# A change to a kernel

A Trainium2 kernel in raw Bass. Each change is traced through the code before it is run; then its result is given, and at the end why.

## The inputs

From the reference program:

~~~python
D_MODEL = 2048
BATCH = 1
SEQ = 256
DEPTH = 1
MLA_HEADS = 8
MLA_Q_RANK = 768
MLA_KV_RANK = 512
MLA_NOPE = 128
MLA_ROPE = 64
MLA_V = 128
ROPE_THETA = 10000.0
Q_BLOCK = 128
NSA_HEADS = 8
NSA_GROUPS = 2
NSA_HPG = NSA_HEADS // NSA_GROUPS
NSA_DK = 192
NSA_DV = 128
CMP_LEN = 32
CMP_STRIDE = 16
CMP_HIDDEN = 256
SLC_LEN = 64
SLC_TOPN = 16
WINDOW = 512
N_BRANCH = 3
NSA_Q_BLOCK = 64
REL_BUCKETS = 32
REL_MAX_DIST = 128
D_FF = 5632
EPS = 1e-6
MIX_WIDTH = MLA_HEADS * MLA_V + NSA_HEADS * NSA_DV
IN_SPLITS = (
    MLA_Q_RANK,
    MLA_KV_RANK,
    MLA_ROPE,
    NSA_HEADS * NSA_DK,
    N_BRANCH * NSA_GROUPS * NSA_DK,
    N_BRANCH * NSA_GROUPS * NSA_DV,
    NSA_HEADS * N_BRANCH,
)
D_IN = sum(IN_SPLITS)
kernel_name = 'hybrid_mla_nsa_macaron_adaln'
_drawn_inputs = setup_inputs
def setup_inputs(seed: int = 0) -> dict:
    key = jax.random.key(seed)
    keys = iter(jax.random.split(key, 40))
    L, D = DEPTH, D_MODEL
    def nrm(shape, s=1.0):
        return jax.random.normal(next(keys), shape, jnp.float32) * s
    def w(shape, fan_in, s=1.0):
        return nrm(shape, s * fan_in ** -0.5)
    def gain(shape):
        return 1.0 + nrm(shape, 0.02)
    return {
        'x': nrm((BATCH, SEQ, D)),
        'c': nrm((BATCH, D)),
        'w_ada': w((L, D, 9 * D), D, 0.5),
        'b_ada': nrm((L, 9 * D), 0.02),
        'norm_ffn1': gain((L, D)),
        'w1_gate': w((L, D, D_FF), D),
        'w1_up': w((L, D, D_FF), D),
        'w1_down': w((L, D_FF, D), D_FF),
        'norm_mix': gain((L, D)),
        'w_in': w((L, D, D_IN), D),
        'mla_q_norm': gain((L, MLA_Q_RANK)),
        'w_uq': w((L, MLA_Q_RANK, MLA_HEADS * (MLA_NOPE + MLA_ROPE)), MLA_Q_RANK),
        'mla_kv_norm': gain((L, MLA_KV_RANK)),
        'w_ukv': w((L, MLA_KV_RANK, MLA_HEADS * (MLA_NOPE + MLA_V)), MLA_KV_RANK),
        'pe_cmp_k': nrm((L, CMP_LEN, NSA_DK), 0.1),
        'w_cmp_k1': w((L, CMP_LEN * NSA_DK, CMP_HIDDEN), CMP_LEN * NSA_DK),
        'w_cmp_k2': w((L, CMP_HIDDEN, NSA_DK), CMP_HIDDEN),
        'pe_cmp_v': nrm((L, CMP_LEN, NSA_DV), 0.1),
        'w_cmp_v1': w((L, CMP_LEN * NSA_DV, CMP_HIDDEN), CMP_LEN * NSA_DV),
        'w_cmp_v2': w((L, CMP_HIDDEN, NSA_DV), CMP_HIDDEN),
        'rel_bias': nrm((REL_BUCKETS, NSA_HEADS), 0.1),
        'w_out': w((L, MIX_WIDTH, D), MIX_WIDTH),
        'norm_ffn2': gain((L, D)),
        'w2_gate': w((L, D, D_FF), D),
        'w2_up': w((L, D, D_FF), D),
        'w2_down': w((L, D_FF, D), D_FF),
        'norm_final': gain((D,)),
    }
def setup_inputs(seed=0):
    import zlib
    import numpy as np
    out = dict(_drawn_inputs(seed))
    spreads = {}
    factors = {'b_ada': 3.779,
     'norm_ffn1': 8.0,
     'norm_mix': 8.0,
     'mla_q_norm': 8.0,
     'mla_kv_norm': 8.0,
     'pe_cmp_k': 8.0,
     'w_cmp_k1': 3.644,
     'w_cmp_k2': 3.633,
     'pe_cmp_v': 40.092,
     'rel_bias': 24.502,
     'norm_ffn2': 23.001,
     'norm_final': 8.504}
    for name, (base, spread) in spreads.items():
        noise = np.random.default_rng([zlib.crc32(name.encode()), seed]).standard_normal(out[name].shape)
        drawn = base * np.exp(spread * noise) if base else spread * noise
        out[name] = __import__('jax').numpy.asarray(drawn.astype(out[name].dtype))
    for name, factor in factors.items():
        out[name] = (out[name] * factor).astype(out[name].dtype)
    return out
~~~

## The kernel

This version passes the check below. Parts that the changes do not touch are left out, as marked.

~~~python
from contextlib import ExitStack
import numpy as np
import concourse.bass as bass
from concourse import mybir
P = 128
F32 = mybir.dt.float32
F32R = mybir.dt.float32r
ALU = mybir.AluOpType
ACT = mybir.ActivationFunctionType
AX = mybir.AxisListType
D, SEQ, FF = 2048, 256, 5632
TT = SEQ // P
KD = D // P
KF = FF // P
CW = 512
Q_RANK, KV_RANK, ROPE, NOPE, VD = 768, 512, 64, 128, 128
HEADS = 8
DK = NOPE + ROPE
GROUPS, HPG = 2, 4
CMP_LEN, CMP_STRIDE, CMP_HID = 32, 16, 256
N_CMP = (SEQ - CMP_LEN) // CMP_STRIDE + 1
BUCKETS, MAX_DIST = 32, 128
EPS = 1e-6
# ... lines 24 to 33 left out
RING = 4
# ... lines 35 to 55 left out
        return min(range(RING), key=lambda s: last[s])
# ... lines 57 to 87 left out
    before, steps, uses, last, step = {}, {}, [0, 0], [None, None], 0
# ... lines 89 to 153 left out
    both = np.stack([np.cos(ang), np.sin(ang)], 1).astype(np.float32)
    return np.ascontiguousarray(both.reshape(TT, P, 2, ROPE // 2).transpose(1, 0, 2, 3))
def decoder_layer(nc, x, c, w_ada, b_ada, norm_ffn1, w1_gate, w1_up, w1_down, norm_mix, w_in,
# ... lines 157 to 164 left out
    def tiles(w):
# ... lines 166 to 173 left out
    with ExitStack() as ctx:
        def sb(name, shape, dt=F32, within=ctx):
            return within.enter_context(nc.sbuf_tensor(name, shape, dt))
        def sem(name):
            return ctx.enter_context(nc.semaphore(name))
        ident = sb("ident", [P, P])
        ones = sb("ones", [P, P])
# ... lines 181 to 186 left out
        VROWS = {"ffn1": 0, "mix": 16, "ffn2": 32, "q": 48, "kv": 54, "c": 58}
# ... lines 188 to 190 left out
        scale_cols = sb("scale_cols", [P, KD])
        stat = sb("stat", [P, 6, 4])
        norm_tmp = sb("norm_tmp", [P, 2, CW])
# ... lines 194 to 204 left out
        with ExitStack() as s:
            hT_hi = sb("hT_hi", [P, KD, SEQ], F32R, within=s)
            hT_lo = sb("hT_lo", [P, KD, SEQ], F32R, within=s)
# ... lines 208 to 210 left out
        with ExitStack() as s:
# ... lines 212 to 216 left out
            bias = sb("bias_toeplitz", [P, HEADS + 1, SEQ], within=s)
# ... lines 218 to 225 left out
        with ExitStack() as s:
            diag_r = sb("diag_rstd", [P, TT, P], within=s)
# ... lines 228 to 261 left out
        rstd_b = sb("rstd_b", [P, SEQ])
# ... lines 263 to 284 left out
        ps = ctx.enter_context(nc.psum_tensor("ps", [P, 8, CW], F32))
        T_BANK, ADA_BANK, MISC_BANK = 4, 6, 7
        raw_landed = [sem(f"raw_landed{s}") for s in range(RING)]
        hi_done, lo_done, mm_done = sem("hi_done"), sem("lo_done"), sem("mm_done")
        ada_landed = [sem(f"ada_landed{s}") for s in range(RING)]
        b_landed = [sem(f"b_landed{s}") for s in range(2)]
        acc_step = sem("acc_step")
        acc_turned, mod_done = sem("acc_turned"), sem("mod_done")
        const_landed, x_landed, rel_landed = sem("const_landed"), sem("x_landed"), sem("rel_landed")
        rel_set, rel_rep_set = sem("rel_set"), sem("rel_rep_set")
        ones_set, rows_set = sem("ones_set"), sem("rows_set")
        v_turned, v_done, silu_c_done = sem("v_turned"), sem("v_done"), sem("silu_c_done")
        rev_mm, rev_done, rev_stored = sem("rev_mm"), sem("rev_done"), sem("rev_stored")
        dve_step, pool_step = sem("dve_step"), sem("pool_step")
        gu = [{n: sem(f"{n}{f}") for n in ("silu_done", "prod_done", "prod_turned", "actT_hi_done",
                                          "actT_lo_done")} for f in range(2)]
        to_rstd, to_T = ("squares", "mean", "root", "xn_done", "tmp_done"), ("turned", "T_hi_done", "T_lo_done")
        nrm = {n: {m: sem(f"{m}_{n}") for m in to_rstd + to_T} for n in ("ffn1", "mix", "ffn2", "mla")}
        nrm["o"] = {m: sem(f"{m}_o") for m in to_T}
        nrm["final"] = {m: sem(f"{m}_final") for m in to_rstd[0:3]}
        gat = {n: sem(n) for n in ("gate_turned", "row_done", "row_stored", "gate_landed")}
        res = {n: {m: sem(f"{m}_{n}") for m in ("bank_read", "x_added")} for n in ("dn0", "wout", "dn1")}
        copied = {n: sem(f"copied_{n}") for n in ("win", "uq", "ukv")}
        A = {n: sem(n) for n in ("bias_landed", "kr_turned", "kr_copied",
# ... lines 309 to 316 left out
        final_done_act = sem("final_done_act")
        final_rstd_done = sem("final_rstd_done")
        final_done, final_b_landed, stored = sem("final_done"), sem("final_b_landed"), sem("stored")
        NORM_OF = {"gu0": "ffn1", "win": "mix", "gu1": "ffn2", "wout": "o"}
        ada_after = {"gu0": 4, "dn0": 4, "win": 0, "gu1": 4}
        NBANKS = {"ffn1": 1, "mix": 4, "ffn2": 2, "mla": 2, "o": 3}
        BY_TILE, HALF_BASE = {"mix": 4, "ffn2": 2}, {"mix": 0, "ffn2": 2 * 4}
        ROW_BANK = (MISC_BANK, T_BANK + 1)
        LAST_CW, SKEW = D // CW - 1, 3
        ACT_PIECES = [(1, 1), (1, 2)]
# ... lines 327 to 333 stand in the diff
        def half_count(n, t, r):
            return HALF_BASE[n] + t * BY_TILE[n] + r + 1
        def rounds(n, r):
            return r + 1 - BY_TILE.get(n, 0)
        rstd_mm, rstd_b_done, shifted = sem("rstd_mm"), sem("rstd_b_done"), sem("shifted")
        def shift_col(n, k):
            c = SHIFT_OF[n] * KD + k
            return mod_cols[:, c:c + 1]
        cw_landed = [sem(f"cw_landed{s}") for s in range(CMP_RING)]
        K_BANK, V_BANK, HID_BANK = 7, 3, 7
        half_used = sem("half_used")
        half_landed = [sem(f"half_landed{s}") for s in range(RING)]
        def ada_use(q, p):
            return 2 * (q - START_CHUNKS) + p // RING + 1
        tile_done = sem("tile_done")
        TILE_BASE, n_units = {}, 0
        for stage in ("dn0", "win", "wout", "dn1"):
# ... lines 351 to 364 left out
        def _(sp):
            def load(U, j, src, width=CW):
# ... lines 367 to 370 left out
                sp.dma_start(dst, src).then_inc(raw_landed[U.slot(j)], 16)
# ... lines 372 to 442 left out
            sp.wait_ge(mm_done, Unit("dn0", D // CW - 1).done(KF // 2 - 1))
            sp.dma_start(w2k[:, :, :], tiles(w_cmp_k2[0])).then_inc(A["cmp_w_landed"], 16)
            sp.dma_start(w2v[:, :, :], tiles(w_cmp_v2[0])).then_inc(A["cmp_w_landed"], 16)
            k1 = w_cmp_k1[0].rearrange("(l d) n -> d l n", d=DK)
            v1 = w_cmp_v1[0].rearrange("(l d) n -> d l n", d=VD)
            for p in range(CMP_FIRST, STAGES["win"][0]):
                U = Unit("win", p)
                for j in range(STAGES["win"][1]):
                    rows_of(w_in_t, LAST_W if WIN_ORDER[p] == STAGES["win"][0] - 1 else CW)(U, j)
                    for m in cmp_load_after((p - CMP_FIRST) * STAGES["win"][1] + j):
# ... lines 453 to 455 left out
                        rows, src = [(P, k1[0:P]), (ROPE, k1[P:DK]), (P, v1)][m // 8]
                        sp.dma_start(cw_ring[0:rows, slot * 2 * CW:(slot + 1) * 2 * CW].rearrange("p (l n) -> p l n", l=4),
                                     src[:, l0:l0 + 4, :]).then_inc(cw_landed[slot], 16)
# ... lines 459 to 503 left out
        def _(pool):
            pool.memset(b_row[:, :, :], 0.0).then_inc(rows_set, 1)
            pool.memset(silu_pad[:, :, :], 0.0).then_inc(rows_set, 1)
            pool.memset(ones[:, :], 1.0).then_inc(ones_set, 1)
# ... lines 508 to 512 left out
            def rotate(t1, t2, cos, sin, tmp):
                nonlocal n_step
                for o, a, b in ((0, t1, cos), (1, t2, sin), (2, t1, sin), (3, t2, cos)):
                    pool.tensor_tensor(tmp[o], a, b, ALU.mult).then_inc(pool_step, 1)
                n_step += 4
                pool.wait_ge(pool_step, n_step)
                pool.tensor_tensor(t1, tmp[0], tmp[1], ALU.subtract).then_inc(pool_step, 1)
                pool.tensor_tensor(t2, tmp[2], tmp[3], ALU.add).then_inc(pool_step, 1)
# ... lines 521 to 529 left out
            pool.wait_ge(mm_done, Unit("dn0", D // CW - 1).done(KF // 2 - 1))
# ... lines 531 to 561 left out
        def _(pe):
# ... lines 563 to 602 left out
            def turn_norm(n, r, src):
                nb = NBANKS[n]
                if n in BY_TILE and nb <= r < nb + BY_TILE[n]:
                    pe.wait_ge(half_tmp, half_count(n, 1, r - nb))
                elif r >= nb:
                    pe.wait_ge(nrm[n]["T_lo_done" if n == "o" else "tmp_done"], rounds(n, r - nb))
                if n == "o" and r < HEADS // 2:
                    pe.wait_ge(A["o_done"], 2 * (NSA + 2 * r + 2))
                elif n == "o":
                    pe.wait_ge(A["cmp_o"], 2 * r + 2)
                for kk in range(2):
                    for t in range(TT):
                        dst = ps[:, t_bank(n, r), (kk * TT + t) * P:(kk * TT + t + 1) * P]
                        mm = pe.transpose(dst, src(2 * r + kk, t), ident[:, :])
                mm.then_inc(nrm[n]["turned"], 1)
            def x_tile(k, t):
                return x_sb[:, t, k * P:(k + 1) * P]
            def spread_rstd(n, bank):
                pe.wait_ge(nrm[n]["xn_done"], 1)
# ... lines 622 to 631 stand in the diff
                    mm = three(ps[:, bank, :], T[0][:, k + kk, t * P:(t + 1) * P], T[1][:, k + kk, t * P:(t + 1) * P],
                               w_hi[:, s, kk * CW:(kk + 1) * CW], w_lo[:, s, kk * CW:(kk + 1) * CW],
                               first and kk == 0, last and kk == 1)
                return mm
            def last_panels(U, T, beside=None):
                L = STAGES[U.stage][1]
                for t in range(TT):
                    for j in range(L - SKEW, L):
# ... lines 640 to 644 left out
                        elif beside is not None:
# ... lines 646 to 648 left out
                        elif j == L - 1:
                            mm.then_inc(tile_done, 1)
            def first_panels(n, U, per, bank, ready, more):
                for t in range(TT):
                    for j in range(RING):
                        if j % per == 0:
                            pe.wait_ge(half_lo, half_count(n, t, j // per))
                        if t == 0:
                            pe.wait_ge(lo_done, U.done(j))
                        ready(j, t)
                        mm = tile_products(U, j, (hT_hi, hT_lo), j // per * 2, t, bank(j) + t, j < per, False)
# ... lines 660 to 667 stand in the diff
                    turn_norm(n, ahead, src)
            def turn_products(f, U):
                pe.wait_ge(gu[f]["prod_done"], U.at(lambda u: 2 * u + 2))
                for b in range(2):
                    for kk in range(2):
                        for t in range(TT):
                            mm = pe.transpose(ps[:, T_BANK + b, (kk * TT + t) * P:(kk * TT + t + 1) * P],
                                              act_sg[:, t, (2 * b + kk) * P:(2 * b + kk + 1) * P], ident[:, :])
                    mm.then_inc(gu[f]["prod_turned"], 1)
            def gate_up_unit(f, U, fresh):
                prev = None if U.first == 0 else before(U)
                def ready(j, t):
                    if j < 2:
                        pe.wait_ge(res["wout"]["bank_read"], 2 * LAST_CW + t + 1 if j == 1 else 2 * LAST_CW)
                def more(j):
                    if j == 0:
                        turn_norm("ffn2", BY_TILE["ffn2"], x_tile)
                if fresh:
                    first_panels("ffn2", U, 2, lambda j: 2 * (j % 2), ready, more)
                for j in range(RING if fresh else 0, KD):
                    if fresh:
                        r = j // 2
                        if j % 2 == 0:
                            rounds_ahead(NORM_OF[U.stage], r)
                            pe.wait_ge(nrm[NORM_OF[U.stage]]["T_lo_done"], rounds(NORM_OF[U.stage], r))
# ... lines 693 to 701 left out
            def turn_gate(f):
                pe.wait_ge(mod_done, GATE_CHUNKS[f])
                c0 = GATE_SEG[f] * KD
                pe.transpose(ps[0:KD, MISC_BANK, 0:P], mod_cols[:, c0:c0 + KD], ident[:, :]).then_inc(gat["gate_turned"], 1)
# ... lines 706 to 733 left out
            pe.transpose(ps[:, MISC_BANK, 0:NV], v_rows[:, :], ident[0:NV, 0:NV]).then_inc(v_turned, 1)
            def turn_start(q):
                turn_ada(Unit("start", q), 0)
            def first_panel(j):
                if j % 2 == 0:
                    pe.wait_ge(nrm["ffn1"]["T_lo_done"], j // 2 + 1)
# ... lines 740 to 756 left out
            pe.wait_ge(rstd_b_done, 1)
            turn_norm("ffn1", 0, x_tile)
            pe.wait_ge(rev_done, HEADS + 1)
            for i in range(START_CHUNKS // 2):
                more = 4 * i + 4 < HALVES
                turn_start(2 * i + 1)
                turn_norm("ffn1", 2 * i + 1, x_tile)
# ... lines 764 to 770 left out
                if more:
                    start_half(4 * i + 5)
                    turn_start(2 * i + 2)
                    turn_norm("ffn1", 2 * i + 2, x_tile)
                    start_half(4 * i + 6)
# ... lines 776 to 792 stand in the diff
            for u in range(1, D // CW):
                down_unit(0, Unit("dn0", u))
            def project_in(U, width=CW):
                L = STAGES["win"][1]
                def ready(j, t):
                    if j == 0:
                        pe.wait_ge(res["dn0"]["bank_read"], 2 * LAST_CW)
                if U.first == 0:
                    first_panels("mix", U, 1, lambda j: 0, ready, lambda j: turn_norm("mix", RING + j, x_tile))
                for j in range(RING if U.first == 0 else 0, L):
# ... lines 803 to 805 left out
                    if U.first == 0:
                        pe.wait_ge(nrm["mix"]["T_lo_done"], rounds("mix", j))
                    panel(U, j, (hT_hi, hT_lo), 2 * j, 0, j == 0, j == L - 1, width, tile_ready)
# ... lines 809 to 812 left out
            def beside_win(p, j):
                if (p, j) == (1, 4):
                    turn_gate(1)
                if (p, j) == (3, 2):
# ... lines 817 to 819 left out
                    pe.transpose(ps[:, MISC_BANK, 64:96], pe_sb[:, DK:DK + VD], id32).then_inc(A["pe_turned"], 1)
                    pe.wait_ge(nrm["mix"]["tmp_done"], rounds("mix", KD // 2 - 1))
# ... lines 822 to 855 left out
            def turn_keys(r):
                k0 = C_NK + 2 * r * DK
                pe.wait_ge(copied["win"], win_copied((k0, k0 + 2 * DK)))
                for i in range(2):
                    for t in range(TT):
                        k0 = C_NK + (2 * r + i) * DK
                        cols = slice(i * SEQ + t * P, i * SEQ + (t + 1) * P)
                        pe.transpose(ps[:, T_BANK, cols], proj[:, t, k0:k0 + P], ident[:, :])
                        mm = pe.transpose(ps[0:ROPE, T_BANK + 1, cols], proj[:, t, k0 + P:k0 + DK], ident[:, :])
                mm.then_inc(A["k_turned"], 1)
            def turn_mla(r):
                if r == 0:
                    pe.wait_ge(A["kT_copied"], 3)
                    pe.wait_ge(A["kT64_copied"], 3)
                    pe.wait_ge(nrm["mla"]["xn_done"], 4)
                c0 = C_Q if r < 3 else C_KV - 6 * P
                turn_norm("mla", r, lambda k, t: proj[:, t, c0 + k * P:c0 + (k + 1) * P])
            def turn_hidden():
                pe.wait_ge(A["hid_done"], 2)
                pe.wait_ge(A["pick_set"], 1)
                for i in range(4):
# ... lines 877 to 883 stand in the diff
            def compressed_keys():
                pe.wait_ge(A["hidT_copied"], 1)
                pe.wait_ge(A["cmp_w_landed"], 32)
                for rows, c0 in ((P, 0), (ROPE, P)):
                    for i in range(2):
# ... lines 889 to 938 left out
            def turn_q(u):
# ... lines 940 to 952 left out
                for t in range(TT):
                    cols = slice(t * P, (t + 1) * P)
# ... lines 955 to 1046 left out
            def project_out(U):
                L = STAGES["wout"][1]
                skewed = SKEW if U.first == LAST_CW else 0
                for j in range(L - skewed):
                    def tile_ready(t):
                        if j == 0 and U.first > 1:
                            pe.wait_ge(res["wout"]["bank_read"], U.at(lambda u: 2 * (u - 2) + t + 1))
                        elif j == 0 and U.first == 1:
                            pe.wait_ge(A["cmp_o"], 2 * HEADS)
                        elif j == 0:
# ... lines 1057 to 1060 left out
                    panel(U, j, (hT_hi, hT_lo), 2 * j, bank_of(U), j == 0, j == L - 1, CW, tile_ready)
# ... lines 1062 to 1066 left out
                        turn_ada(Unit("late", 2), 0)
                if skewed:
                    last_panels(U, (hT_hi, hT_lo))
            pe.wait_ge(A["pT_copied"], last)
            first_rounds("o", o_tile)
# ... lines 1072 to 1078 stand in the diff
                    gate_up_unit(1, U, False)
            down_unit(1, Unit("dn1", 0))
            for u in range(1, D // CW):
                down_unit(1, Unit("dn1", u))
        @block.scalar
        def _(act):
            def hi(U, j):
# ... lines 1086 to 1088 left out
                if free is not None:
                    act.wait_ge(mm_done, free)
                act.activation(part(U, w_hi, s), part(U, raw, s), ACT.Copy).then_inc(hi_done, 1)
# ... lines 1092 to 1095 left out
            def actT(f, U):
                for b in range(2):
                    act.wait_ge(gu[f]["prod_turned"], U.at(lambda u: 2 * u + b + 1))
                    at = U.at(lambda u: (4 * u + 2 * b) * SEQ)
                    act.activation(act_hi[:, :, :].rearrange("p k n -> p (k n)")[:, bass.ds(at, CW)],
                                   ps[:, T_BANK + b, :], ACT.Copy).then_inc(gu[f]["actT_hi_done"], 1)
# ... lines 1102 to 1106 left out
            def x_squares(n, added, U):
                c0 = U.at(lambda u: u * CW)
                for t in range(TT):
                    if added is not None:
                        act.wait_ge(added, U.at(lambda u: 2 * u + t + 1))
                    act.activation(norm_tmp[:, t, :], x_sb[:, t, bass.ds(c0, CW)], ACT.Square,
                                   accum_out=x_sq[:, t, bass.ds(U.at(lambda u: u), 1)]).then_inc(nrm[n]["squares"], 1)
                act.wait_ge(nrm[n]["squares"], U.at(lambda u: 2 * u + 2))
            def last_squares(n, added, t):
                c0 = LAST_CW * CW
                act.wait_ge(added, 2 * LAST_CW + t + 1)
                act.activation(act_sg[:, t, :], x_sb[:, t, c0:c0 + CW], ACT.Square,
                               accum_out=x_sq[:, t, LAST_CW:LAST_CW + 1]).then_inc(nrm[n]["squares"], 1)
                act.wait_ge(nrm[n]["squares"], 2 * LAST_CW + t + 1)
# ... lines 1121 to 1137 stand in the diff
                    src = ps[:, T_BANK + r % NBANKS[n], :]
                else:
                    act.wait_ge(nrm[n]["tmp_done"], rounds(n, r))
                    src = norm_tmp[:, r % 2, :]
                if n == "ffn1":
                    act.wait_ge(mod_done, r // 2 * 2 + 2)
                    for kk in range(2):
                        at = src[:, kk * SEQ:(kk + 1) * SEQ]
                        ins = act.activation(at, at, ACT.Identity, bias=shift_col(n, k + kk))
                    ins.then_inc(shifted, 1)
                    act.wait_ge(shifted, r + 1)
                if n in ("mix", "ffn2"):
                    for kk in range(2):
                        ins = act.activation(T[:, k + kk, :], src[:, kk * SEQ:(kk + 1) * SEQ], ACT.Identity,
                                             bias=shift_col(n, k + kk))
                else:
                    ins = act.activation(T[:, k:k + 2, :].rearrange("p k n -> p (k n)"), src, ACT.Copy)
                ins.then_inc(nrm[n]["T_hi_done"], 1)
            def copy_rstd(n, bank):
                act.wait_ge(rstd_mm, RSTD_USE[n])
                act.activation(rstd_b[:, :], ps[:, bank, 0:SEQ], ACT.Copy).then_inc(rstd_b_done, 1)
# ... lines 1159 to 1184 left out
            act.activation(silu_c[:, :], v_cols[:, VROWS["c"]:NV], ACT.Silu).then_inc(silu_c_done, 1)
            act.wait_ge(rows_set, 2)
            act.activation(silu_pad[:, :, 0], v_cols[:, VROWS["c"]:NV], ACT.Silu).then_inc(silu_c_done, 1)
            def fresh_unit(n, U, per, added):
                hi(U, 0)
# ... lines 1190 to 1196 stand in the diff
                for j in range(2, RING):
# ... lines 1198 to 1206 stand in the diff
                        round_hi(n, j // per, hT_hi, j // per * 2)
            def gate_up_unit(f, U):
                for j in range(KD):
                    hi(U, j)
                    if j == 1:
# ... lines 1212 to 1226 left out
            def copy_bias_rows(first, last):
                for h in range(first, last):
                    act.wait_ge(rev_mm, h + 1)
                    act.activation(rev_b[:, h, :], ps[:, h % 4, 0:384], ACT.Copy, scale=1.0 / SCALE).then_inc(rev_done, 1)
# ... lines 1231 to 1255 left out
            def copy_keys(r):
                act.wait_ge(A["k_turned"], r + 1)
                act.activation(key_pair(kT128, r),
                               ps[:, T_BANK, :].rearrange("p (k n) -> p k n", k=2), ACT.Copy).then_inc(A["kT_copied"], 1)
# ... lines 1260 to 1266 left out
            def copy_hidden(i):
                act.wait_ge(A["cw_used"], (16, 24)[i])
                act.activation(hid[:, i, :], ps[:, (K_BANK, V_BANK)[i], 0:CMP_HID], ACT.Copy).then_inc(A["hid_done"], 1)
# ... lines 1270 to 1306 left out
            act.activation(gates[:, :, :], proj[:, :, C_NG:D_IN], ACT.Exp, scale=-1.0).then_inc(A["gates_exp"], 1)
# ... lines 1308 to 1318 left out
            act.activation(krT[ROPE:P, :], ps[ROPE:P, T_BANK, 0:SEQ], ACT.Copy).then_inc(A["kr_copied"], 1)
            def copy_q(u):
# ... lines 1321 to 1327 left out
                act.activation(qkT[:, e % 2, :], ps[:, T_BANK, :], ACT.Copy).then_inc(A["qk_copied"], 1)
            def exps(u):
                for t in range(TT):
                    act.wait_ge(A["maxed"], 2 * u + t + 1)
                    sl = slice(t * P, t * P + (t + 1) * P)
                    act.activation(probs[:, u % 2, sl], probs[:, u % 2, sl], ACT.Exp, bias=neg_max[:, u, t:t + 1],
                                   scale=-1.0, accum_out=row_sum[:, u, t:t + 1]).then_inc(A["exped"], 1)
            def copy_p(u):
# ... lines 1336 to 1338 left out
                act.activation(probsT[:, u % 2, :], ps[:, 6 + u % 2, 0:3 * P], ACT.Copy).then_inc(A["pT_copied"], 1)
            last = NSA + HEADS
            for s in range(last + 3):
# ... lines 1342 to 1345 left out
                if s == NSA + 3:
                    for t in range(TT):
                        act.wait_ge(A["cmp_ready"], t + 1)
                        pc = cmp_p[:, t, 0:SEQ].rearrange("p (h n) -> p h n", n=32)[:, :, 0:CMP_IN_REACH[t]]
                        act.activation(pc, pc, ACT.Exp, scale=SCALE).then_inc(A["cmp_exped"], 1)
                if s == last:
                    for t in range(TT):
                        act.wait_ge(A["cmp_turned"], t + 1)
                        act.activation(cmp_pT[:, t, :], ps[:, T_BANK + t, 0:SEQ], ACT.Copy).then_inc(A["cmp_copied"], 1)
# ... lines 1355 to 1379 left out
            for t, piece in ACT_PIECES:
                sl = slice(piece * CW, (piece + 1) * CW)
                act.activation(x_sb[:, t, sl], x_sb[:, t, sl], ACT.Copy, scale=stat[:, 5, t:t + 1]).then_inc(final_done_act, 1)
        @block.vector
        def _(dve):
            steps = 0
            def then_wait(ins):
                nonlocal steps
                steps += 1
                ins.then_inc(dve_step, 1)
# ... lines 1390 to 1426 left out
            def rstd(n, parts):
                w = parts[-1][1]
                for i, (a, b, size) in enumerate(parts):
                    ins = dve.tensor_scalar(stat[:, 1, a:b], stat[:, 0, a:b], 1.0 / size, EPS, ALU.mult, ALU.add)
                ins.then_inc(nrm[n]["mean"], 1)
# ... lines 1432 to 1434 left out
                then_wait(dve.tensor_tensor(e, r, r, ALU.mult))
                then_wait(dve.tensor_tensor(e, e, v, ALU.mult))
                then_wait(dve.tensor_scalar(e, e, -0.5, 1.5, ALU.mult, ALU.add))
                then_wait(dve.tensor_tensor(out_, r, e, ALU.mult))
            def x_rstd(n):
                dve.wait_ge(nrm[n]["squares"], 2 * (D // CW))
                then_wait(dve.tensor_reduce(stat[:, 0, 0:TT], x_sq[:, :, :], AX.X, ALU.add))
                rstd(n, [(0, TT, D)])
            def early_mean(n):
                dve.wait_ge(nrm[n]["squares"], 2 * LAST_CW)
                then_wait(dve.tensor_reduce(stat[:, 0, 0:TT], x_sq[:, :, 0:LAST_CW], AX.X, ALU.add))
                dve.tensor_scalar(stat[:, 0, 0:TT], stat[:, 0, 0:TT], 1.0 / D, EPS, ALU.mult, ALU.add)\
                   .then_inc(nrm[n]["mean"], 1)
            def root_of_tile(n, t):
# ... lines 1449 to 1451 left out
                then_wait(dve.scalar_tensor_tensor(v, x_sq[:, t, LAST_CW:LAST_CW + 1], 1.0 / D, part_mean, ALU.mult, ALU.add))
                dve.wait_ge(nrm[n]["root"], t + 1)
                then_wait(dve.reciprocal(r, root))
                then_wait(dve.scalar_tensor_tensor(e, r, r, v, ALU.mult, ALU.mult))
                then_wait(dve.tensor_scalar(e, e, -0.5, 1.5, ALU.mult, ALU.add))
                return r, e
            def norm_tile(n, t):
                r, e = root_of_tile(n, t)
                dve.tensor_scalar(diag_r[:, t, :], ident[:, :], r, e, ALU.mult, ALU.mult).then_inc(nrm[n]["xn_done"], 1)
            def norm_x(n):
                x_rstd(n)
                for t in range(TT):
                    ins = dve.tensor_scalar(diag_r[:, t, :], ident[:, :], stat[:, 5, t:t + 1], None, ALU.mult)
                ins.then_inc(nrm[n]["xn_done"], 1)
            def make_scale(n, seg, mods):
                dve.wait_ge(mod_done, mods)
                g0 = VROWS[n]
# ... lines 1469 to 1480 stand in the diff
                    dst, src = (a[:, kk * SEQ:(kk + 1) * SEQ]
                                for a in (norm_tmp[:, r % 2, :], ps[:, t_bank(n, r), :]))
                    if n == "mla":
                        ins = dve.tensor_scalar(dst, src, v_cols[:, VROWS["q"] + k:VROWS["q"] + k + 1], None, ALU.mult)
                    else:
# ... lines 1486 to 1509 stand in the diff
                    k = 2 * r + kk
                    ins = dve.scalar_tensor_tensor(hT_lo[:, k, :], norm_tmp[:, r % 2, kk * SEQ:(kk + 1) * SEQ],
                                                   shift_col(n, k), hT_hi[:, k, :].bitcast(F32), ALU.add, ALU.subtract)
                ins.then_inc(nrm[n]["T_lo_done"], 1)
            def o_lo(r):
                dve.wait_ge(nrm["o"]["T_hi_done"], r + 1)
                dve.tensor_tensor(hT_lo[:, 2 * r:2 * r + 2, :].rearrange("p k n -> p (k n)"),
                                  ps[:, T_BANK + r % NBANKS["o"], :],
                                  hT_hi[:, 2 * r:2 * r + 2, :].rearrange("p k n -> p (k n)").bitcast(F32), ALU.subtract)\
                   .then_inc(nrm["o"]["T_lo_done"], 1)
            def product(f, U):
                dve.wait_ge(mm_done, U.done(KD - 1))
                for t in range(TT):
                    dve.wait_ge(gu[f]["silu_done"], U.at(lambda u: 2 * u + t + 1))
                    dve.tensor_tensor(act_sg[:, t, :], act_sg[:, t, :], ps[:, 2 + t, :], ALU.mult)\
                       .then_inc(gu[f]["prod_done"], 1)
            def actT_low(f, U):
                flat = [a[:, :, :].rearrange("p k n -> p (k n)") for a in (act_hi, act_lo)]
                for b in range(2):
                    dve.wait_ge(gu[f]["actT_hi_done"], U.at(lambda u: 2 * u + b + 1))
                    at = U.at(lambda u: (4 * u + 2 * b) * SEQ)
# ... lines 1531 to 1537 stand in the diff
                for t in tiles:
# ... lines 1539 to 1544 stand in the diff
                dve.wait_ge(s["x_added"], U.at(lambda u: 2 * u + tiles[-1] + 1))
            dve.memset(rel_sb[:, :], 0.0).then_inc(rel_set, 1)
            dve.wait_ge(rel_set, 1)
            dve.memset(rel_sb[BUCKETS:BUCKETS + 1, :], 1.0).then_inc(rel_set, 1)
            dve.wait_ge(v_turned, 1)
            dve.tensor_copy(v_cols[:, :], ps[:, MISC_BANK, 0:NV]).then_inc(v_done, 1)
# ... lines 1551 to 1553 left out
            def first_features(i):
                cols = slice(4 * i, 4 * i + 4)
                g0 = VROWS["ffn1"]
                dve.wait_ge(mod_done, 2 * i + 1)
                then_wait(dve.scalar_tensor_tensor(scale_cols[:, cols], mod_cols[:, KD + 4 * i:KD + 4 * i + 4], 1.0,
                                                   v_cols[:, g0 + 4 * i:g0 + 4 * i + 4], ALU.add, ALU.mult))
                round_tmp("ffn1", 2 * i)
# ... lines 1561 to 1565 left out
            norm_x("ffn1")
            add_start(1)
            first_features(0)
            for i in range(START_CHUNKS // 2):
                sum_start(2 * i + 1)
                first_lo(4 * i)
                round_tmp("ffn1", 2 * i + 1)
# ... lines 1573 to 1575 left out
                    sum_start(2 * i + 2)
                    first_features(i + 1)
                    add_start(2 * i + 3)
            def fresh_unit(U, n, scale, mods, per, prev, gate):
                make_scale(n, scale, mods)
# ... lines 1581 to 1588 stand in the diff
                lo_half(n, 0, 1)
                if per == 1:
                    round_half(n, 0, 2)
                lo(U, 2)
                norm_tile(n, 1)
                if per == 1:
                    lo_half(n, 0, 2)
                    round_half(n, 0, 3)
                lo(U, 3)
                if per == 1:
                    lo_half(n, 0, 3)
                for r in range(0, BY_TILE[n], 2):
                    round_half(n, 1, r)
                    round_half(n, 1, r + 1)
                    lo_half(n, 1, r)
                    lo_half(n, 1, r + 1)
                for j in range(RING, STAGES[U.stage][1]):
                    if j % per == 0:
                        round_tmp(n, j // per)
                    lo(U, j)
                    if j % per == 0:
                        round_lo(n, j // per)
            def ada_between(U, j):
# ... lines 1612 to 1618 left out
                if U.stage == "dn0" and j in (17, 21):
# ... lines 1620 to 1628 left out
            def scale_by_final():
                early_mean("final")
                dve.wait_ge(final_b_landed, 16)
                for t in range(TT):
                    at = x_sb[:, t, 0:LAST_CW * CW]
                    then_wait(dve.tensor_tensor(at, at, final_b[:, 0:LAST_CW * CW], ALU.mult))
# ... lines 1635 to 1665 left out
            def copy_positions():
                dve.wait_ge(A["pe_turned"], 1)
                for i, rows in enumerate((P, ROPE, P)):
                    ins = dve.tensor_copy(peT[0:rows, i, :], ps[0:rows, MISC_BANK, 32 * i:32 * i + 32])
                then_wait(ins)
# ... lines 1671 to 1682 left out
            def scale_mla():
                dve.wait_ge(nrm["mla"]["squares"], 4)
                rstd("mla", [(0, TT, Q_RANK), (TT, 2 * TT, KV_RANK)])
                for i, (c0, w) in enumerate(((C_Q, Q_RANK), (C_KV, KV_RANK))):
                    for t in range(TT):
                        at = proj[:, t, c0:c0 + w]
                        dve.tensor_scalar(at, at, stat[:, 5, 2 * i + t:2 * i + t + 1], None, ALU.mult)\
                           .then_inc(nrm["mla"]["xn_done"], 1)
# ... lines 1691 to 1723 left out
            def copy_values():
                dve.wait_ge(A["kc_mm"], 2)
                for g in range(GROUPS):
                    for h in range(HPG):
                        rows, cols = slice(32 * h, 32 * h + N_CMP), slice(h * VD, (h + 1) * VD)
                        dve.tensor_copy(v_cmp[rows, g, cols], ps[rows, 6 + g, cols]).then_inc(A["vc_copied"], 1)
# ... lines 1730 to 1733 left out
            then_wait(dve.tensor_scalar(gates[:, :, :], gates[:, :, :], 1.0, None, ALU.add))
# ... lines 1735 to 1768 left out
            def outputs(u):
# ... lines 1770 to 1773 left out
                if nsa:
                    then_wait(dve.tensor_tensor(coef[:, u, :], coef[:, u, :], gates[:, :, 3 * h + 1 + u % 2], ALU.mult))
                dve.wait_ge(A["pv_done"], u + 1)
                o = o_nsa if nsa else o_mla
                for t in range(TT):
                    dst, src = o[:, t, h * VD:(h + 1) * VD], ps[:, u % 2, t * P:(t + 1) * P]
                    if nsa and u % 2:
                        dve.wait_ge(A["o_done"], 2 * u)
                        ins = dve.scalar_tensor_tensor(dst, src, coef[:, u, t:t + 1], dst, ALU.mult, ALU.add)
                    else:
                        ins = dve.tensor_scalar(dst, src, coef[:, u, t:t + 1], None, ALU.mult)
                    ins.then_inc(A["o_done"], 1)
# ... lines 1786 to 1803 left out
            def cmp_coef(t):
                s = cmp_stat[:, 2 + t, 0:HEADS]
                dve.wait_ge(A["cmp_exped"], t + 1)
                then_wait(dve.tensor_reduce(s, cmp_view(t, cmp_p[:, t, 0:SEQ]), AX.X, ALU.add))
# ... lines 1808 to 1867 left out
            def last_residual(t):
                U, cols = Unit("dn1", LAST_CW), slice(LAST_CW * CW, D)
# ... lines 1870 to 1877 left out
            def final_piece(t, c):
                sl = slice(c * CW, (c + 1) * CW)
                if c == LAST_CW:
                    ins = dve.scalar_tensor_tensor(x_sb[:, t, sl], x_sb[:, t, sl], stat[:, 5, t:t + 1], final_b[:, sl],
                                                   ALU.mult, ALU.mult)
                else:
                    ins = dve.tensor_scalar(x_sb[:, t, sl], x_sb[:, t, sl], stat[:, 5, t:t + 1], None, ALU.mult)
# ... lines 1885 to 1917 left out
~~~

## The check

Each version is built for the chip and then run in the instruction-level simulator with its race detector on. The run must end, and the outputs must be finite and agree with the reference within bounds. A version can fail by a data race, a semaphore race, a deadlock, NaN or inf, wrong values, a read of memory that it has not written, or a refusal by the build. The simulator fills memory that was never written with NaN and refuses most reads of bytes that still belong to an earlier tile.

## Change 1, to the kernel above

~~~diff
--- before.py
+++ after.py
@@ -327,7 +327,8 @@
         FINAL_PIECES = [(0, 0), (0, 1), (0, 2), (0, 3), (1, 3), (1, 0)]
         KEY_BANK = (T_BANK, 2, T_BANK)
         SHIFT_OF = {"ffn1": 0, "mix": 3, "ffn2": 6}
-        RSTD_USE = {"ffn1": 1, "mix": 2, "ffn2": 4}
+        RSTD_USE = {"ffn1": 1, "mix": 2, "ffn2": 3}
+        half_turned = sem("half_turned")
         half_tmp, half_hi, half_lo = sem("half_tmp"), sem("half_hi"), sem("half_lo")
         def t_bank(n, r):
             return (T_BANK, T_BANK + 1, T_BANK + 2, 2)[r % 4] if n == "mix" else T_BANK + r % NBANKS[n]
@@ -622,10 +623,15 @@
                 for t in range(TT):
                     mm = pe.matmul(ps[:, bank, t * P:(t + 1) * P], ones[:, :], diag_r[:, t, :], start=True, stop=True)
                 mm.then_inc(rstd_mm, 1)
-            def spread_tile(n, t):
+            def turn_scaled(n, t, r):
                 pe.wait_ge(nrm[n]["xn_done"], t + 1)
-                pe.matmul(ps[:, MISC_BANK, t * P:(t + 1) * P], ones[:, :], diag_r[:, t, :], start=True, stop=True)\
-                    .then_inc(rstd_mm, 1)
+                if t == 1:
+                    pe.wait_ge(half_tmp, half_count(n, 0, r))
+                for kk in range(2):
+                    at = (kk * TT + t) * P
+                    mm = pe.matmul(ps[:, t_bank(n, r), at:at + P], x_tile(2 * r + kk, t), diag_r[:, t, :],
+                                   start=True, stop=True)
+                mm.then_inc(half_turned, 1)
             def tile_products(U, j, T, k, t, bank, first, last):
                 s = U.slot(j)
                 for kk in range(2):
@@ -660,8 +666,11 @@
                         if t == 1:
                             mm.then_inc(mm_done, 1)
                             more(j)
-                        elif j == RING - 2:
-                            spread_tile(n, 1)
+                        elif j >= RING - 2:
+                            for r in range(min(BY_TILE[n], RING - 1)) if j < RING - 1 else range(RING - 1, BY_TILE[n]):
+                                turn_scaled(n, 1, r)
+                            if j == RING - 1:
+                                spread_rstd(n, MISC_BANK)
             def rounds_ahead(n, r, src=x_tile):
                 ahead = r + NBANKS[n] - 1
                 if r >= 1 and ahead < KD // 2:
@@ -776,17 +785,16 @@
                     start_half(4 * i + 7)
             first_panel(KD - 2)
             first_panel(KD - 1)
-            def first_rounds(n, src, added=None):
-                if n in BY_TILE:
-                    spread_tile(n, 0)
+            def first_rounds(n, src):
                 for r in range(NBANKS[n]):
-                    if added is not None:
-                        pe.wait_ge(added, 2 * (r // 2) + 2)
                     if n == "mix" and r == 2:
                         pe.wait_ge(mod_done, ADA_OF["win", 1][0][0])
                     if n == "mix" and r == 3:
                         pe.wait_ge(res["dn0"]["bank_read"], 2 * LAST_CW + 1)
-                    turn_norm(n, r, src)
+                    if n in BY_TILE:
+                        turn_scaled(n, 0, r)
+                    else:
+                        turn_norm(n, r, src)
             for U in units(pe, "gu0", 1, FF // CW):
                 gate_up_unit(0, U, False)
             down_unit(0, Unit("dn0", 0))
@@ -877,7 +885,7 @@
                     mm = pe.matmul(ps[:, HID_BANK, i * 32:(i + 1) * 32], hid[:, i // 2, i % 2 * P:(i % 2 + 1) * P],
                                    pick[:, :], start=True, stop=True)
                 mm.then_inc(A["hid_turned"], 1)
-            first_rounds("mix", x_tile, res["dn0"]["x_added"])
+            first_rounds("mix", x_tile)
             for p, u in enumerate(WIN_ORDER):
                 project_in(Unit("win", p), LAST_W if u == STAGES["win"][0] - 1 else CW)
             n = GROUPS * N_CMP
@@ -1072,7 +1080,7 @@
             project_out(Unit("wout", 0))
             for u in range(1, STAGES["wout"][0]):
                 project_out(Unit("wout", u))
-            first_rounds("ffn2", x_tile, res["wout"]["x_added"])
+            first_rounds("ffn2", x_tile)
             gate_up_unit(1, Unit("gu1", 0), True)
             for a, b in ((1, 5), (5, FF // CW)):
                 for U in units(pe, "gu1", a, b):
@@ -1121,17 +1129,12 @@
                 act.wait_ge(nrm[n]["mean"], 1)
                 act.activation(stat[:, 2, t:t + 1], x_sq[:, t, LAST_CW:LAST_CW + 1], ACT.Sqrt, scale=1.0 / D,
                                bias=stat[:, 0, t:t + 1]).then_inc(nrm[n]["root"], 1)
-            def copy_rstd_tile(n, t):
-                act.wait_ge(rstd_mm, RSTD_USE[n] + t)
-                act.activation(rstd_b[:, t * P:(t + 1) * P], ps[:, MISC_BANK, t * P:(t + 1) * P], ACT.Copy)\
-                   .then_inc(rstd_b_done, 1)
             def hi_half(n, t, r):
+                cols = slice(t * P, (t + 1) * P)
                 act.wait_ge(half_tmp, half_count(n, t, r))
-                for kk in range(2):
-                    k, at = 2 * r + kk, kk * SEQ + t * P
-                    ins = act.activation(hT_hi[:, k, t * P:(t + 1) * P], norm_tmp[:, r % 2, at:at + P], ACT.Identity,
-                                         bias=shift_col(n, k))
-                ins.then_inc(half_hi, 1)
+                act.activation(hT_hi[:, 2 * r:2 * r + 2, cols],
+                               norm_tmp[:, r % 2, :].rearrange("p (k n) -> p k n", k=2)[:, :, cols], ACT.Copy)\
+                   .then_inc(half_hi, 1)
             def round_hi(n, r, T, k):
                 if n == "o":
                     act.wait_ge(nrm[n]["turned"], r + 1)
@@ -1190,7 +1193,6 @@
                 load_root_table()
                 last_squares(n, added, 0)
                 hi(U, 1)
-                copy_rstd_tile(n, 0)
                 hi_half(n, 0, 0)
                 last_squares(n, added, 1)
                 hi_half(n, 0, 1)
@@ -1198,9 +1200,10 @@
                     hi(U, j)
                     if j < BY_TILE[n]:
                         hi_half(n, 0, j)
-                copy_rstd_tile(n, 1)
                 for r in range(BY_TILE[n]):
                     hi_half(n, 1, r)
+                    if r == 0:
+                        copy_rstd(n, MISC_BANK)
                 for j in range(RING, STAGES[U.stage][1]):
                     hi(U, j)
                     if j % per == 0:
@@ -1469,12 +1472,12 @@
                 then_wait(dve.scalar_tensor_tensor(scale_cols[:, :], mod_cols[:, seg * KD:(seg + 1) * KD], 1.0,
                                                    v_cols[:, g0:g0 + KD], ALU.add, ALU.mult))
             def round_tmp(n, r):
-                dve.wait_ge(nrm[n]["turned"], r + 1)
+                dve.wait_ge(nrm[n]["turned"], rounds(n, r))
                 if n in BY_TILE and r < BY_TILE[n] + 2:
                     dve.wait_ge(half_lo, half_count(n, 1, r - 2))
                 elif r >= 2:
                     dve.wait_ge(nrm[n]["T_lo_done"], rounds(n, r - 2))
-                if r == 0 and n in RSTD_USE:
+                if r == BY_TILE.get(n, 0) and n in RSTD_USE:
                     dve.wait_ge(rstd_b_done, RSTD_USE[n])
                 for kk in range(2):
                     k = 2 * r + kk
@@ -1486,24 +1489,20 @@
                         ins = dve.scalar_tensor_tensor(dst, src, scale_cols[:, k:k + 1], rstd_b[:, :], ALU.mult, ALU.mult)
                 ins.then_inc(nrm[n]["tmp_done"], 1)
             def round_half(n, t, r):
-                dve.wait_ge(nrm[n]["turned"], r + 1)
+                dve.wait_ge(half_turned, half_count(n, t, r))
                 if r >= 2:
                     dve.wait_ge(half_lo, half_count(n, t, r - 2))
-                if r == 0:
-                    dve.wait_ge(rstd_b_done, RSTD_USE[n] + t)
                 for kk in range(2):
                     k, at = 2 * r + kk, kk * SEQ + t * P
-                    ins = dve.scalar_tensor_tensor(norm_tmp[:, r % 2, at:at + P], ps[:, t_bank(n, r), at:at + P],
-                                                   scale_cols[:, k:k + 1], rstd_b[:, t * P:(t + 1) * P], ALU.mult, ALU.mult)
+                    ins = dve.tensor_scalar(norm_tmp[:, r % 2, at:at + P], ps[:, t_bank(n, r), at:at + P],
+                                            scale_cols[:, k:k + 1], shift_col(n, k), ALU.mult, ALU.add)
                 ins.then_inc(half_tmp, 1)
             def lo_half(n, t, r):
+                cols = slice(t * P, (t + 1) * P)
                 dve.wait_ge(half_hi, half_count(n, t, r))
-                for kk in range(2):
-                    k, at = 2 * r + kk, kk * SEQ + t * P
-                    ins = dve.scalar_tensor_tensor(hT_lo[:, k, t * P:(t + 1) * P], norm_tmp[:, r % 2, at:at + P],
-                                                   shift_col(n, k), hT_hi[:, k, t * P:(t + 1) * P].bitcast(F32),
-                                                   ALU.add, ALU.subtract)
-                ins.then_inc(half_lo, 1)
+                dve.tensor_tensor(hT_lo[:, 2 * r:2 * r + 2, cols],
+                                  norm_tmp[:, r % 2, :].rearrange("p (k n) -> p k n", k=2)[:, :, cols],
+                                  hT_hi[:, 2 * r:2 * r + 2, cols].bitcast(F32), ALU.subtract).then_inc(half_lo, 1)
             def round_lo(n, r):
                 dve.wait_ge(nrm[n]["T_hi_done"], rounds(n, r))
                 for kk in range(2):
@@ -1531,7 +1530,7 @@
                     dve.tensor_tensor(flat[1][:, bass.ds(at, CW)], ps[:, T_BANK + b, :],
                                       flat[0][:, bass.ds(at, CW)].bitcast(F32), ALU.subtract)\
                        .then_inc(gu[f]["actT_lo_done"], 1)
-            def residual(U, gate, tiles=range(TT)):
+            def residual(U, gate, tiles=range(TT), between=None):
                 s = res[U.stage]
                 dve.wait_ge(gat["gate_landed"], 16 * (("dn0", "wout", "dn1").index(U.stage) + 1))
                 at = U.at(lambda u: u * CW)
@@ -1539,6 +1538,8 @@
                     wait_products(dve, U, t)
                     dve.tensor_tensor(act_sg[:, t, :], ps[:, bank_of(U) + t, :], gate[:, bass.ds(at, CW)], ALU.mult)\
                        .then_inc(s["bank_read"], 1)
+                    if between is not None:
+                        between()
                     dve.wait_ge(s["bank_read"], U.at(lambda u: 2 * u + t + 1))
                     xs = x_sb[:, t, bass.ds(at, CW)]
                     dve.tensor_tensor(xs, xs, act_sg[:, t, :], ALU.add).then_inc(s["x_added"], 1)
@@ -1581,8 +1582,7 @@
                 lo(U, 0)
                 residual(prev, gate, (0,))
                 norm_tile(n, 0)
-                residual(prev, gate, (1,))
-                round_half(n, 0, 0)
+                residual(prev, gate, (1,), lambda: round_half(n, 0, 0))
                 round_half(n, 0, 1)
                 lo_half(n, 0, 0)
                 lo(U, 1)
~~~

### Trace

**Step 1. The diff in order.**
- `RSTD_USE["ffn2"]` goes from 4 to 3, and a semaphore `half_turned` is added.
- `spread_tile` becomes `turn_scaled`: two fp32 matmuls of `x_tile` with `diag_r[:, t, :]` into `t_bank(n, r)`.
- `first_panels` issues the tile 1 `turn_scaled` calls at j = 2 and 3 (t = 0), then `spread_rstd` into bank 7.
- `first_rounds` loses the `x_added` waits and calls `turn_scaled(n, 0, r)`.
- `copy_rstd_tile` goes. `hi_half` becomes one Copy from `norm_tmp` to `hT_hi`.
- In `fresh_unit` on ACT, `copy_rstd` now follows `hi_half(n, 1, 0)`.
- `round_tmp` counts `turned` by `rounds` and takes its `rstd_b_done` wait at r = BY_TILE.
- `round_half` waits on `half_turned`, scales and adds the shift. `lo_half` is one subtract.
- `residual` gains `between`; `round_half(n, 0, 0)` runs inside the tile 1 residual.

**Step 2. Arithmetic of the new matmul.** The Trainium skill's TensorE page gives `lhsT.T @ rhs`. With lhsT = x[tokens, features] and rhs = diag(r·e), the result is features × tokens, scaled per token. `round_half` then computes value·scale + shift, so `hi_half` needs only a copy and `lo_half` a subtract. The operands are SBUF fp32 in, PSUM out. `tensor_scalar` has one PSUM tensor and two fp32 pointer scalars. Legal.

**Step 3. Counts.** `half_turned` for mix: tile 0 gives 1..4; tile 1 gives 5, 6, 7 at j = 2 and 8 at j = 3. For ffn2: 9, 10, then 11, 12 at j = 2, with `range(3, 2)` empty. `half_count` gives the same numbers. `turned` first rises at mix r = 4, where `rounds` = 1; for ffn2, r = 2 gives 1. `rstd_mm` and `rstd_b_done` reach 1, 2, 3, matching `RSTD_USE`. These close.

**Step 4. Are the removed `x_added` waits needed?** `xn_done` = 1 comes from `norm_tile(n, 0)` after `residual(prev, gate, (0,))`, which ends in a wait on `x_added`; tile 0 of x is complete then. `xn_done` = 2 follows tile 1 likewise. `spread_rstd` waits only for 1, but PE has already waited for 2 in `turn_scaled(n, 1, 0)`. Closed by `pe.wait_ge(nrm[n]["xn_done"], t + 1)`.

**Step 5. PSUM banks.** Tile 1 of round r writes the bank whose tile 0 half DVE reads. `pe.wait_ge(half_tmp, half_count(n, 0, r))` orders that. `turn_norm("mix", 4)` waits for `half_tmp` 5, the tile 1 read of round 0. Mix round 3 uses bank 2 behind `bank_read` 7. Bank 7 is rewritten for the next use long after `copy_rstd`. `start=True` clears bits, not data, and nothing accumulates in these banks.

**Step 6. Deadlock.** DVE, mix: residual 0, `norm_tile` 0, tile 1 multiply, `round_half(0,0)` on `half_turned` 1. PE gives that on `xn_done` 1, already posted. ACT's `last_squares(1)` waits for `x_added` 8, which DVE posts without needing ACT in between. PE at t = 0, j = 2 needs `half_lo` 3 and `xn_done` 2; DVE passes `norm_tile` 1 before `lo_half(0,2)`. ACT's `copy_rstd` needs PE past j = 3, which needs `half_lo` 4 and `lo_done` of panel 3; ACT issued its part before. For ffn2 the same chain runs with two rounds. No cycle in the printed lines.

**Step 7. `norm_tmp`.** Round 0 writes slot 0 inside the residual. The earlier `x_squares` writes of that slot are behind ACT's `root` increment, which `norm_tile` 0 waited for. Rounds 2 and 3 wait for `half_lo` of r − 2. The two token halves occupy different columns. Closed.

**Step 8. Lifetime of `diag_r`.** Formerly each tile of `diag_r` had one reader, `spread_tile`, and the first `hT_hi` write came after `copy_rstd_tile` and `round_half`, so behind that read. Now `diag_r[:, 0, :]` is read by four mix matmul rounds and again by `spread_rstd` at j = 3. Does anything else use those bytes in that span? The allocation is printed:

`with ExitStack() as s: hT_hi = sb("hT_hi", [P, KD, SEQ], F32R, within=s)`
and later
`with ExitStack() as s: diag_r = sb("diag_rstd", [P, TT, P], within=s)`.

Both are the first buffers of scopes whose tensors are released when the scope closes, so later scopes can take the same addresses. `diag_r` is 2·128·4 = 1024 bytes per partition; `hT_hi[:, 0, :]` is 256·4 = 1024. If both scopes begin at one offset, `diag_r[:, t, :]` is exactly `hT_hi[:, 0, t*P:(t+1)*P]`. Lines 218 to 225 are left out, so the offset is not proved.

**Step 9. Does the old order fit that sharing?** Formerly `hi_half(0,0)` wrote `hT_hi[:, 0, 0:128]` only after `spread_tile(n, 0)` had read `diag_r[:, 0, :]`; `hi_half(1,0)` wrote columns 128..255 only after `copy_rstd_tile(n, 1)`. `norm_tile(n, 1)` wrote its half before that. In "wout", `hT_hi[:, 0]` is read at j = 0, before the tile products that `residual` awaits. These old accesses are consistent with the sharing.

**Step 10. The new order under it.** For mix, PE issues `turn_scaled(0,0)`, then rounds 1, 2, 3, all reading `diag_r[:, 0, :]`. DVE, on `half_turned` 1, does `round_half(0,0)` and posts `half_tmp` 1. ACT then passes `act.wait_ge(half_tmp, half_count(n, 0, 0))`, i.e. 1, and writes `hT_hi[:, 0:2, 0:128]`. Nothing makes ACT wait for rounds 1 to 3; round 2 even stands behind a `mod_done` wait. That is an unordered read and write of the same bytes. Later `spread_rstd` reads `diag_r[:, 0, :]` after `hT_hi` replaced it, in an ordered way, and the simulator refuses most such reads. ffn2 repeats both.

**Step 11. Weighing.** Counts, banks, operands and waits close. The one open fault is the longer life of `diag_r` in a scoped allocation that appears to share bytes with `hT_hi`. There the race between ACT's first `hi_half` and PE's later `turn_scaled` rounds is met before any comparison of values. The hidden allocation lines keep a pass possible, in which case the riskiest access is the tile 1 bank write closed by the `half_tmp` wait. The forecast is a data race.

Verdict before the run: it fails with a data race (chance of passing: 36 in 100).

### Result

The version passed the check. It also gave the right result on a Trainium2 chip.

## Why change 1 passed

A near version failed with a data race:

~~~text
PsumBankConflict: PSUM bank conflict (core 0): DVE READ(ps) and the earlier Activation READ(ps) both use PSUM bank 4, partitions 0-31, and nothing orders them: the earlier instruction is Activation instruction #381 and engine DVE is only synchronized with Activation instructions through #378.
Prior Instruction I-9025 : ACT Activation out=[dt.float32r@hT_hi_set+256:[[4096, 128], [1, 128]]] in=[dt.float32@ps_set+2304:[[4096, 128], [1, 128]], dt.float32@mod_cols_set+49:[[144, 128], [1, 1]], dt.float32@scale_cols_set+1:[[16, 128], [1, 1]], 0] func=ActivationFunctionType.Identity  update:S[half_hi]++1
[cut]
~~~

From that version to this one (the hunks that bear on the fault; 8 others are left out):

~~~diff
--- before.py
+++ after.py
@@ -626,14 +624,13 @@
                     mm = pe.matmul(ps[:, bank, t * P:(t + 1) * P], ones[:, :], diag_r[:, t, :], start=True, stop=True)
                 mm.then_inc(rstd_mm, 1)
-            def spread_tile(n, t):
+            def turn_scaled(n, t, r):
                 pe.wait_ge(nrm[n]["xn_done"], t + 1)
-                pe.matmul(ps[:, MISC_BANK, t * P:(t + 1) * P], ones[:, :], diag_r[:, t, :], start=True, stop=True)\
-                    .then_inc(rstd_mm, 1)
-            def turn_scaled(n, t):
-                pe.wait_ge(nrm[n]["xn_done"], t + 1)
+                if t == 1:
+                    pe.wait_ge(half_tmp, half_count(n, 0, r))
                 for kk in range(2):
                     at = (kk * TT + t) * P
-                    mm = pe.matmul(ps[:, t_bank(n, 0), at:at + P], x_tile(kk, t), diag_r[:, t, :], start=True, stop=True)
-                mm.then_inc(first_turned, 1)
+                    mm = pe.matmul(ps[:, t_bank(n, r), at:at + P], x_tile(2 * r + kk, t), diag_r[:, t, :],
+                                   start=True, stop=True)
+                mm.then_inc(half_turned, 1)
             def tile_products(U, j, T, k, t, bank, first, last):
                 s = U.slot(j)
@@ -1133,22 +1130,10 @@
                 act.activation(stat[:, 2, t:t + 1], x_sq[:, t, LAST_CW:LAST_CW + 1], ACT.Sqrt, scale=1.0 / D,
                                bias=stat[:, 0, t:t + 1]).then_inc(nrm[n]["root"], 1)
-            def copy_rstd_tile(n, t):
-                act.wait_ge(rstd_mm, RSTD_USE[n] + t)
-                act.activation(rstd_b[:, t * P:(t + 1) * P], ps[:, MISC_BANK, t * P:(t + 1) * P], ACT.Copy)\
-                   .then_inc(rstd_b_done, 1)
             def hi_half(n, t, r):
+                cols = slice(t * P, (t + 1) * P)
                 act.wait_ge(half_tmp, half_count(n, t, r))
-                for kk in range(2):
-                    k, at = 2 * r + kk, kk * SEQ + t * P
-                    ins = act.activation(hT_hi[:, k, t * P:(t + 1) * P], norm_tmp[:, r % 2, at:at + P], ACT.Identity,
-                                         bias=shift_col(n, k))
-                ins.then_inc(half_hi, 1)
-            def first_hi(n, t):
-                act.wait_ge(first_turned, first_count(n, t))
-                for k in range(2):
-                    at = k * SEQ + t * P
-                    ins = act.activation(hT_hi[:, k, t * P:(t + 1) * P], ps[:, t_bank(n, 0), at:at + P], ACT.Identity,
-                                         bias=shift_col(n, k), scale=scale_cols[:, k:k + 1])
-                ins.then_inc(half_hi, 1)
+                act.activation(hT_hi[:, 2 * r:2 * r + 2, cols],
+                               norm_tmp[:, r % 2, :].rearrange("p (k n) -> p k n", k=2)[:, :, cols], ACT.Copy)\
+                   .then_inc(half_hi, 1)
             def round_hi(n, r, T, k):
                 if n == "o":
@@ -1209,6 +1194,5 @@
                 last_squares(n, added, 0)
                 hi(U, 1)
-                first_hi(n, 0)
-                copy_rstd_tile(n, 0)
+                hi_half(n, 0, 0)
                 last_squares(n, added, 1)
                 hi_half(n, 0, 1)
@@ -1217,8 +1201,8 @@
                     if j < BY_TILE[n]:
                         hi_half(n, 0, j)
-                first_hi(n, 1)
-                copy_rstd_tile(n, 1)
-                for r in range(1, BY_TILE[n]):
+                for r in range(BY_TILE[n]):
                     hi_half(n, 1, r)
+                    if r == 0:
+                        copy_rstd(n, MISC_BANK)
                 for j in range(RING, STAGES[U.stage][1]):
                     hi(U, j)
@@ -1506,35 +1490,18 @@
                 ins.then_inc(nrm[n]["tmp_done"], 1)
             def round_half(n, t, r):
-                dve.wait_ge(nrm[n]["turned"], r)
+                dve.wait_ge(half_turned, half_count(n, t, r))
                 if r >= 2:
                     dve.wait_ge(half_lo, half_count(n, t, r - 2))
-                if r == 1:
-                    dve.wait_ge(rstd_b_done, RSTD_USE[n] + t)
                 for kk in range(2):
                     k, at = 2 * r + kk, kk * SEQ + t * P
-                    ins = dve.scalar_tensor_tensor(norm_tmp[:, r % 2, at:at + P], ps[:, t_bank(n, r), at:at + P],
-                                                   scale_cols[:, k:k + 1], rstd_b[:, t * P:(t + 1) * P], ALU.mult, ALU.mult)
+                    ins = dve.tensor_scalar(norm_tmp[:, r % 2, at:at + P], ps[:, t_bank(n, r), at:at + P],
+                                            scale_cols[:, k:k + 1], shift_col(n, k), ALU.mult, ALU.add)
                 ins.then_inc(half_tmp, 1)
-            def first_tmp(n, t):
-                dve.wait_ge(first_turned, first_count(n, t))
-                for k in range(2):
-                    at = k * SEQ + t * P
-                    ins = dve.tensor_scalar(norm_tmp[:, 0, at:at + P], ps[:, t_bank(n, 0), at:at + P], scale_cols[:, k:k + 1],
-                                            shift_col(n, k), ALU.mult, ALU.add)
-                ins.then_inc(half_tmp, 1)
-            def first_low(n, t):
+            def lo_half(n, t, r):
                 cols = slice(t * P, (t + 1) * P)
-                dve.wait_ge(half_hi, half_count(n, t, 0))
-                dve.wait_ge(half_tmp, half_count(n, t, 0))
-                dve.tensor_tensor(hT_lo[:, 0:2, cols], norm_tmp[:, 0, :].rearrange("p (k n) -> p k n", k=2)[:, :, cols],
-                                  hT_hi[:, 0:2, cols].bitcast(F32), ALU.subtract).then_inc(half_lo, 1)
-            def lo_half(n, t, r):
                 dve.wait_ge(half_hi, half_count(n, t, r))
-                for kk in range(2):
-                    k, at = 2 * r + kk, kk * SEQ + t * P
-                    ins = dve.scalar_tensor_tensor(hT_lo[:, k, t * P:(t + 1) * P], norm_tmp[:, r % 2, at:at + P],
-                                                   shift_col(n, k), hT_hi[:, k, t * P:(t + 1) * P].bitcast(F32),
-                                                   ALU.add, ALU.subtract)
-                ins.then_inc(half_lo, 1)
+                dve.tensor_tensor(hT_lo[:, 2 * r:2 * r + 2, cols],
+                                  norm_tmp[:, r % 2, :].rearrange("p (k n) -> p k n", k=2)[:, :, cols],
+                                  hT_hi[:, 2 * r:2 * r + 2, cols].bitcast(F32), ALU.subtract).then_inc(half_lo, 1)
             def round_lo(n, r):
                 dve.wait_ge(nrm[n]["T_hi_done"], rounds(n, r))
@@ -1614,8 +1583,7 @@
                 residual(prev, gate, (0,))
                 norm_tile(n, 0)
-                residual(prev, gate, (1,))
-                first_tmp(n, 0)
-                first_low(n, 0)
+                residual(prev, gate, (1,), lambda: round_half(n, 0, 0))
                 round_half(n, 0, 1)
+                lo_half(n, 0, 0)
                 lo(U, 1)
                 lo_half(n, 0, 1)
@@ -1630,9 +1598,5 @@
                 if per == 1:
                     lo_half(n, 0, 3)
-                first_tmp(n, 1)
-                first_low(n, 1)
-                round_half(n, 1, 1)
-                lo_half(n, 1, 1)
-                for r in range(2, BY_TILE[n], 2):
+                for r in range(0, BY_TILE[n], 2):
                     round_half(n, 1, r)
                     round_half(n, 1, r + 1)
~~~

The easiest break is two engines in one PSUM bank of round 0. The near version's message names that pair: a DVE read and an Activation read of `ps` in bank 4, partitions 0-31. The Activation reads `ps_set+2304`, which is bank 4 (2048) plus 256, with bias `mod_cols_set+49`, the mix shift column 1. This is `first_hi(n, 0)` at k = 1. The DVE reader is likely `first_tmp`, as both waited only on `first_turned`.

Now `hi_half` reads `norm_tmp[:, r % 2, :]` in SBUF, behind `act.wait_ge(half_tmp, half_count(n, t, r))`. DVE's `round_half` is thus the only reader of the bank's scaled halves. PE's tile 1 write there waits `pe.wait_ge(half_tmp, half_count(n, 0, r))`. DVE's tile 1 read waits `half_turned`, 5 for mix round 0.

The deciding rule is the message's, and the PSUM page agrees. It records `PSUM_COLLISION` on every tested execute for ScalarE read against VectorE read in one bank and quadrant, when the two streams overlapped. The near version on a chip: not run. This version also gave the right result on a chip.

The trace in hindsight. Step 11 went wrong; steps 8 to 10 hold as statements under a condition. Step 8 said "If both scopes begin at one offset", and step 11 made a forecast of it. Step 11 took equal offsets as likely; step 9 showed only that the old accesses it named did not contradict sharing, which is not evidence for it. No printed line gives the two buffers one address. The pass speaks against that sharing: step 10's own `spread_rstd` would then read, on any schedule, bytes of `diag_r` last written as `hT_hi`, and the simulator refuses most such reads. The passing version therefore does not show the fault.

Step 5 ordered PE writes against DVE reads, correctly, but did not say that ACT does not read these banks in the half rounds. The printed `norm_tmp` source of `hi_half` shows it, and that is where the near version failed. The counts in step 3 and the chain in step 6 recount correctly; those steps supported a pass.

To carry over. When a change moves work between engines on a PSUM result, list every engine that touches each bank and find the wait between each pair, reads against reads included. Do not forecast a race on shared bytes from an offset that no printed line gives.
